# Transformer block: attention with gating mixer, then gated feed-forward in seven products

A Trainium2 kernel in raw Bass, and a series of changes to it. Each change is traced through the code, then its result is given.

The kernel runs one block over 2048 rows in 16 tiles of 128: a first pass for attention and a spatial gate, a second (`tile2`) for the output projection, the residual and the feed-forward norm, then 22 `group` passes for the gated feed-forward and a down-projection loop. Each engine has its own instruction stream, and hand-placed semaphores carry all ordering between them. In a group, TensorE forms seven products per half `n` in the four banks of `GU[u]`, with each operand split into a high and a low part. Scalar copies and applies tanh, Vector combines the products through `u2`, `u3` and `v22`, and GpSimd, outside the groups, handles powers and late residual adds. PSUM is shared over time: `S` takes the transposes of `h2n` during `tile2` and is half of `GU[1]` in the groups, while `quarters` collects the transposed tiles that SP stores to `h2_d`.

## The inputs

The reference program's inputs, by name, type and shape:

~~~text
x: float32 [1, 2048, 1024]
norm_mix_pre: float32 [1, 1024]
norm_mix_post: float32 [1, 1024]
w_in: float32 [1, 1024, 1792]
attn_sinks: float32 [1, 8]
sgu_ln_g: float32 [1, 512]
sgu_ln_b: float32 [1, 512]
sgu_w: float32 [1, 4, 128, 128]
sgu_b: float32 [1, 4, 128]
norm_out_attn: float32 [1, 512]
norm_out_sgu: float32 [1, 512]
w_out: float32 [1, 1024, 1024]
norm_ffn_pre: float32 [1, 1024]
norm_ffn_post: float32 [1, 1024]
w_gate: float32 [1, 1024, 2816]
w_up: float32 [1, 1024, 2816]
w_down: float32 [1, 2816, 1024]
~~~

## The kernel

This version passes the check below. Parts that the changes do not touch are left out, as marked.

~~~python
import numpy as np
import concourse.bass as bass
from concourse import mybir
F32 = mybir.dt.float32
F32R = mybir.dt.float32r
BF16 = mybir.dt.bfloat16
ALU = mybir.AluOpType
ACT = mybir.ActivationFunctionType
AX_X = mybir.AxisListType.X
P = 128
SEQ, D = 2048, 1024
KD = D // P
TILES = SEQ // P
HD, NH, KVH = 64, 8, 2
PAIRS = NH // KVH
AW = NH * HD
SW = 512
SG = SW // P
CH = 64
QKV = AW + 2 * KVH * HD
WIN = QKV + 2 * SW
DFF = 2816
BLK = 1024
NB = SEQ // BLK
BT = BLK // P
BP = BT // 2
GW = 256
NG = DFF // GW
GROUPS = NB * NG
HK = KD // 2
Q = HK * P
RAWS = 6
A11, A12, A22, L1, L2, L3, L4 = range(7)
B12, B22, B11, B21, R3, R1, R2, R4 = range(8)
UP_PRODUCTS = [(A11, B11), (L1, R1), (L2, R2), (L3, R3), (A12, B21), (L4, B22), (A22, R4)]
DOWN_PRODUCTS = [A11, L2, L3, A22, L1, L4, A12]
EPS = 1e-6
NEG = -1e30
def build_kernel(nc, x, x_t, w_in, w_out, w_gu, w_dn, gain_in, gain_out, post_mix, pre_ffn,
                 post_ffn, sinks, ln_g, ln_b, sgu_wt, sgu_bt, rope, out):
    mix_d = nc.dram_tensor("mix_d", (SEQ, D), F32).ap()
    x1_d = nc.dram_tensor("x1_d", (SEQ, D), F32).ap()
    h2_d = nc.dram_tensor("h2_d", (NB, P, BP, 7, Q), F32).ap()
    act_d = nc.dram_tensor("act_d", (NB, P, 7, BP, NG, P), F32).ap()
    KB = 1024
    START = 1152
    def at(name, kb, shape, dt=F32):
        return nc.alloc_sbuf_tensor_at(name, [P] + list(shape), dt, offset=START + int(kb * KB))
# ... lines 49 to 118 left out
    def small(name, *shape):
        t = at(name, place[0], shape)
        place[0] += (4 * int(np.prod(shape)) + 31) // 32 * 32 / KB
        return t
# ... lines 123 to 138 left out
    T0 = nc.alloc_psum_tensor("T0", [P, 512], F32)
    T1 = nc.alloc_psum_tensor("T1", [P, 512], F32)
    S = nc.alloc_psum_tensor("S", [P, 2, 512], F32)
    ZA = nc.alloc_psum_tensor("ZA", [P, 2, 512], F32)
    ZB = nc.alloc_psum_tensor("ZB", [P, 2, 512], F32)
    T = [T0, T1]
    M = [ZA, ZB]
    GU = [[T0[:, :], T1[:, :], ZA[:, 0, :], ZA[:, 1, :]], [ZB[:, 0, :], ZB[:, 1, :], S[:, 0, :], S[:, 1, :]]]
    DN = [T0[:, :], T1[:, :]]
    sem = nc.alloc_semaphore
    def pair(name):
        return [sem(f"{name}{i}") for i in range(2)]
# ... lines 151 to 181 left out
    v22_done, v12_done, v21_done = sem("v22_done"), sem("v12_done"), sem("v21_done")
    th_done, sil_done, act_done, act_sums, act_out = sem("th_done"), sem("sil_done"), sem("act_done"), sem("act_sums"), sem("act_out")
    tb_in, tb_sub_in = [sem(f"tb_in{i}") for i in range(4)], pair("tb_sub_in")
    tb_sum, tb_hi_done, tb_split = sem("tb_sum"), sem("tb_hi_done"), sem("tb_split")
# ... lines 186 to 192 left out
    def rows(t):
        return bass.ds(t * P, P)
    def flat(ap):
        return ap.rearrange("p a n -> p (a n)")
    def chunk(c):
        return slice(c * P, (c + 1) * P)
    def passed(e, name):
        e.sem_inc(name, 1)
    def final_tile(f):
        return 2 * f + 1 if f < TILES // 2 else 2 * f - TILES
    def add_x1(e, f):
        t = final_tile(f)
        e.wait_ge(x1r_in[f % 2], 16 * (f // 2 + 1))
        e.wait_ge(yf_done, f + 1)
        e.tensor_tensor(y[:, t, :], y[:, t, :], x1r[f % 2][:, :], ALU.add).then_inc(out_done, 1)
    def use_q(k):
        return 2 * k
    def use_p(k):
        return 2 * k + 1
    def over_tiles(e, body):
        body(0, 0, 0, 0, True)
        body(0, 1, 1, 0, True)
        with e.Fori(1, TILES // 2 - 1) as j:
            for par in range(2):
                body(j, par, 2, 0, True)
        body(TILES // 2 - 1, 0, 2, 0, False)
        body(TILES // 2 - 1, 1, 2, 1, False)
    def over_groups(e, body):
        for b in range(NB):
            body(b * NG, b, True, False)
            with e.Fori(1, NG - 1) as g:
                body(b * NG + g, b, False, False)
            body(b * NG + NG - 1, b, False, True)
    PIECES = [(c, wq_hi, wq_lo, slice(0, QKV)) for c in range(KD)] + \
             [(c, wg_hi, wg_lo, slice(QKV, WIN)) for c in range(KD)]
    def piece(i):
        c, hi, lo, w = PIECES[i]
        return c, w, wraw[i % RAWS][:, 0:w.stop - w.start], hi[:, c, :], lo[:, c, :]
    block = nc.Block()
    with block:
        @block.sync
        def _(e):
# ... lines 235 to 250 left out
            for m in (2, 3):
                e.wait_ge(ssx_done, m - 1)
                e.dma_start(xt[m % 2][:, :], x[m * P:(m + 1) * P, :]).then_inc(x_in[m % 2], 16)
            def tile(k, par, more, ahead=True):
                if more:
                    e.wait_ge(ssx_done, k + 3)
# ... lines 257 to 263 left out
            with e.Fori(0, TILES // 2 - 2) as j:
                for par in range(2):
                    tile(j * 2 + par, par, True)
            for k in range(TILES - 4, TILES - 2):
                tile(k, k % 2, False)
# ... lines 269 to 285 left out
            def load_mix(k, par):
                e.wait_ge(mixT_full, 2 * k - 2)
                e.dma_start(mixin[par][:, :], mix_d[rows(k), :]).then_inc(mix_in[par], 16)
            def h2_store(j):
                e.wait_ge(sums_done, 4 * j + 4)
                e.dma_start(h2_d[j // BP, :, j % BP, :, :], quarters[:, 1:8, :]).then_inc(h2_out, 16)
            def load_s(b, i):
                e.dma_start(s_raw[i][:, :, :], h2_d[b, :, :, UP_PRODUCTS[i][0], :]).then_inc(s_in[i], 16)
            def load_t(n):
                if n >= 2:
                    e.wait_ge(prod_done, 7 * n - 8)
                e.dma_start(t_raw[n % 2][:, 0:4, :], w_gu[n // 2 % NG, n % 2, :, :, :]).then_inc(t_in[n % 2], 16)
            def act_store(g):
                e.wait_ge(act_sums, 4 * g + 4)
                e.dma_start(act_d[g // NG, :, :, :, g % NG, :].rearrange("p s t n -> p (s t) n"),
                            ac[:, 1:8, :].rearrange("p s (t n) -> p (s t) n", n=P)).then_inc(act_out, 16)
            def tile2(k):
                j, par = k // 2, k % 2
                if k + 3 < TILES:
                    load_mix(k + 3, 1 - par)
                if k == TILES - 1:
                    e.wait_ge(mm2_full, TILES)
                    load_t(1)
                    load_s(0, 5)
                    load_s(0, 6)
                e.wait_ge(x1_done, k + 1)
                e.dma_start(x1_d[rows(k), :], xres[par][:, :]).then_inc(x1_out[par], 16)
                if k:
                    if k == TILES - 2:
                        e.wait_ge(wout_half, 1)
                        load_s(0, 3)
                        load_s(0, 4)
                    if par == 0:
                        h2_store(j - 1)
                    if k < TILES - 1:
                        e.wait_ge(h2n_done, k)
                        e.wait_ge(x1_out[1 - par], 16 * (j + par))
                        e.dma_start(xres[1 - par][:, :], x[rows(k + 1), :]).then_inc(xres_in[1 - par], 16)
            for k in range(TILES):
# ... lines 325 to 353 left out
            def load_tb(i, kh, nh, c):
                e.dma_start(tb_raw[i % 2][:, half[c], :], w_dn[kh, nh, :, half[c], :]).then_inc(tb_in[i % 2 * 2 + c], 16)
            def load_sub(i, kh, nh, c):
                e.dma_start(tb_sub[i % 2][:, half[c], :], w_dn[kh, nh, :, half[c], :]).then_inc(tb_sub_in[c], 16)
# ... lines 358 to 363 left out
            def load_x1(f):
                if f >= 2:
                    e.wait_ge(out_done, f - 1)
                e.dma_start(x1r[f % 2][:, :], x1_d[rows(final_tile(f)), :]).then_inc(x1r_in[f % 2], 16)
            def store_out(f):
                t = final_tile(f)
                e.wait_ge(out_done, f + 1)
                e.dma_start(out[rows(t), :], y[:, t, :]).then_inc(out_stored, 16)
# ... lines 372 to 378 left out
            for it in range(7 * TILES // 2):
# ... lines 380 to 406 left out
                if i == 4 and m == 2:
                    for p in range(2):
                        e.wait_ge(x1_out[p], 8 * TILES)
                    load_x1(0)
                    load_x1(1)
# ... lines 412 to 425 left out
        def _(e):
# ... lines 427 to 435 left out
            def rstd_x(m, par):
                e.wait_ge(msx_ready, m + 1)
                e.tensor_tensor(rstdx[:, par:par + 1], msx[:, par:par + 1], mhalf[:, 0:1],
                                ALU.pow).then_inc(rstdx_ready, 1)
            def tile(j, par, before, last, ahead):
# ... lines 441 to 446 left out
                e.tensor_tensor(qrot[:, :].rearrange("p (i kv d) -> p kv i d", kv=KVH, d=HD),
                                ropeA[:, 0:AW].rearrange(qv, kv=KVH, d=HD),
                                ropeB[:, 0:AW].rearrange(qv, kv=KVH, d=HD), ALU.add).then_inc(rot_done, 1)
                e.tensor_tensor(krot[:, :], ropeA[:, AW:AW + P], ropeB[:, AW:AW + P],
                                ALU.add).then_inc(rot_done, 1)
                if not before:
                    e.wait_ge(consts, 16 * 7)
# ... lines 454 to 460 left out
                    e.wait_ge(gel_done, k + 1)
                    rstd_x(k + 2, par)
                e.wait_ge(vhat_done, k + 1)
                e.tensor_tensor(vn1[:, :], vhat[:, :], lng[:, :], ALU.mult).then_inc(vn1_done, 1)
                if before:
                    e.wait_ge(g_full, k)
                e.wait_ge(vn1_done, k + 1)
                e.tensor_tensor(vn[:, :], vn1[:, :], lnb[:, :], ALU.add).then_inc(vn_ready, 1)
                e.wait_ge(ms2_ready, k + 1)
                e.tensor_tensor(rs2[:, :], ms2[:, :], mhalf[:, 0:2], ALU.pow).then_inc(rs2_ready, 1)
            rstd_x(0, 0)
            rstd_x(1, 1)
            over_tiles(e, tile)
            def tile2(j, par, before, last, ahead):
                k = 2 * j + par
                e.wait_ge(msm_ready, k + 1)
                e.tensor_tensor(rstdm[:, par:par + 1], msm[:, par:par + 1], mhalf[:, 0:1],
                                ALU.pow).then_inc(rstdm_ready, 1)
                e.wait_ge(msy_ready, k + 1)
                e.tensor_tensor(rstdy[:, par:par + 1], msy[:, par:par + 1], mhalf[:, 0:1],
                                ALU.pow).then_inc(rstdy_ready, 1)
            tile2(0, 0, 0, 0, True)
            tile2(0, 1, 1, 0, True)
            with e.Fori(1, TILES // 2 - 2) as j:
                for par in range(2):
                    tile2(j, par, 2, 0, True)
            for par in range(2):
                tile2(TILES // 2 - 2, par, 2, 0, True)
            tile2(TILES // 2 - 1, 0, 2, 0, False)
            tile2(TILES // 2 - 1, 1, 2, 1, False)
            e.wait_ge(ssy_done, TILES)
            for f in range(TILES):
                e.wait_ge(msf_ready, f + 1)
                if f >= 2:
                    e.wait_ge(yf_done, f - 1)
                e.tensor_tensor(rstdf[:, f % 2:f % 2 + 1], msf[:, f % 2:f % 2 + 1], mhalf[:, 0:1],
                                ALU.pow).then_inc(rstdf_ready, 1)
                if f < TILES - 1:
                    add_x1(e, f)
        @block.scalar
        def _(e):
            def stats_x(m, j, par):
                e.wait_ge(x_in[par], 16 * (j + 1))
                e.activation(squares1[:, :], xt[par][:, :], ACT.Square,
                             accum_out=ssx[:, par:par + 1]).then_inc(ssx_done, 1)
                e.wait_ge(ssx_done, m + 1)
                e.activation(msx[:, par:par + 1], ssx[:, par:par + 1], ACT.Copy, scale=1.0 / D,
                             bias=EPS).then_inc(msx_ready, 1)
            def h_hi(j, par):
                e.wait_ge(hT_in[par], 16 * j + 16)
                e.activation(hT_hi[par][:, :], hT_raw[par][:, :], ACT.Copy).then_inc(h_hi_done, 1)
            def tile(j, par, before, last, ahead):
                k = 2 * j + par
# ... lines 514 to 577 left out
            over_tiles(e, tile)
            def quarter_copies(k, j, odd, first=False):
                if not (odd or first):
                    e.wait_ge(h2_out, 16 * j)
                for i in range(2):
                    e.wait_ge(h2T_full, 2 * k + i + 1)
                    e.activation(quarters[:, (0, 3)[i] if odd else 1 + i, :], S[:, i, :], ACT.Copy)\
                        .then_inc(quarter_done, 1)
            def tile2(j, par, before, last, ahead, split=0):
                k = 2 * j + par
                if not last and before:
                    mix_hi(k + 1, 1 - par)
                if split == 4:
                    s_hi_part(0, 3)
                    s_hi_part(0, 4)
                if split == 1:
                    s_hi_part(0, 0)
                if split == 2:
                    s_hi_part(0, 1)
                    s_hi_part(0, 2)
                if split == 3:
                    t_hi_parts(0, 0)
                e.wait_ge(mm2_full, k + 1)
                e.activation(squares2[:, :], flat(M[par][:, :, :]), ACT.Square,
                             accum_out=ssm[:, par:par + 1]).then_inc(ssm_done, 1)
                e.wait_ge(ssm_done, k + 1)
                e.activation(msm[:, par:par + 1], ssm[:, par:par + 1], ACT.Copy, scale=1.0 / D,
                             bias=EPS).then_inc(msm_ready, 1)
                if before:
                    quarter_copies(k - 1, j, par == 0, before == 1)
                e.wait_ge(x1_done, k + 1)
                e.activation(squares2[:, :], xres[par][:, :], ACT.Square,
                             accum_out=ssy[:, par:par + 1]).then_inc(ssy_done, 1)
                e.wait_ge(ssy_done, k + 1)
                e.activation(msy[:, par:par + 1], ssy[:, par:par + 1], ACT.Copy, scale=1.0 / D,
                             bias=EPS).then_inc(msy_ready, 1)
            def s_hi_part(b, i):
                e.wait_ge(s_in[i], 16 * b + 16)
                e.activation(s_hi[i][:, :, :], s_raw[i][:, :, :], ACT.Copy).then_inc(s_hi_done, 1)
            def t_hi_parts(n, u):
                e.wait_ge(t_in[u], 8 * (n - u) + 16)
                if not isinstance(n, int) or n >= 2:
                    e.wait_ge(prod_done, 7 * n - 8)
                e.activation(t_hi[u][:, 0:3, :], t_raw[u][:, 1:4, :], ACT.Copy).then_inc(t_hi_done, 1)
                e.wait_ge(tsum_done, 4 * n + 2)
                e.activation(t_hi[u][:, 3:5, :], t_raw[u][:, 4:6, :], ACT.Copy).then_inc(t_hi_done, 1)
                e.wait_ge(tsum_done, 4 * n + 4)
                e.activation(t_hi[u][:, 5:7, :], t_raw[u][:, 6:8, :], ACT.Copy).then_inc(t_hi_done, 1)
            tile2(0, 0, 0, 0, True)
            tile2(0, 1, 1, 0, True)
            with e.Fori(1, TILES // 2 - 2) as j:
                for par in range(2):
                    tile2(j, par, 2, 0, True)
            for k in range(TILES - 4, TILES - 1):
                tile2(k // 2, k % 2, 2, 0, True, k - TILES + 5)
            tile2(TILES // 2 - 1, 1, 2, 1, False, 4)
            def copies(n, u):
                e.wait_ge(prod_done, 7 * n + 1)
                if not isinstance(n, int) or n:
                    e.wait_ge(u2_done, n)
                e.activation(p1[:, :], GU[u][0], ACT.Copy).then_inc(pcopy_done, 1)
                e.wait_ge(prod_done, 7 * n + 2)
                if not isinstance(n, int) or n:
                    e.wait_ge(v22_done, n)
                e.activation(p5[:, :], GU[u][1], ACT.Copy).then_inc(pcopy_done, 1)
            def tanh(i, src):
                e.activation(th[i][:, :], src, ACT.Tanh, scale=0.5).then_inc(th_done, 1)
            def group(g, b, first, last):
                n = 2 * g
                if first and b == 0:
                    e.wait_ge(h2n_done, TILES)
                if first and b:
                    for i in range(4, 7):
                        s_hi_part(b, i)
                copies(n, 0)
                if first and b == 0:
                    s_hi_part(0, 5)
                    s_hi_part(0, 6)
                    for p in range(2):
                        e.wait_ge(x1_out[p], 8 * TILES)
                t_hi_parts(n + 1, 1)
                if first and b == 0:
                    quarter_copies(TILES - 1, 0, True)
                e.wait_ge(v22_done, n + 1)
                if not (first and b == 0):
                    e.wait_ge(sil_done, 4 * g - 1)
                tanh(0, v22[:, :])
                e.wait_ge(prod_done, 7 * n + 5)
                if not (first and b == 0):
                    e.wait_ge(sil_done, 4 * g)
                tanh(1, GU[0][0])
                e.wait_ge(v12_done, n + 1)
                e.wait_ge(sil_done, 4 * g + 1)
                tanh(0, v12[:, :])
                e.wait_ge(v21_done, n + 1)
                e.wait_ge(sil_done, 4 * g + 2)
                tanh(1, v21[:, :])
                copies(n + 1, 1)
                if not (last and b + 1 == NB):
                    t_hi_parts(n + 2, 0)
                if last and b + 1 < NB:
                    for i in range(4):
                        s_hi_part(b + 1, i)
            over_groups(e, group)
            half = [slice(0, 6), slice(6, NG)]
            def tb_hi_part(i, c):
                e.activation(tb_hi[i % 2][:, half[c], :], tb_raw[i % 2][:, half[c], :], ACT.Copy).then_inc(tb_hi_done, 1)
# ... lines 685 to 708 left out
            for it in range(7 * TILES // 2):
# ... lines 710 to 714 left out
                if m in (5, 6 if i else 7) and i < 6:
                    c = m // 6
                    if i == 0:
                        e.wait_ge(tb_sum, 3 + 3 * c)
                    elif i < 4:
                        e.wait_ge(tb_sum, (8, 12, 14)[i - 1] - 1 + c)
                    else:
# ... lines 722 to 734 left out
        def _(e):
# ... lines 736 to 739 left out
            def rope_products(m, par):
                e.wait_ge(zqkv_full, m + 1)
                if not isinstance(m, int) or m:
                    e.wait_ge(rot_done, 2 * m)
                e.wait_ge(rstdx_ready, m + 1)
# ... lines 745 to 756 left out
            def tile(j, par, before, last, ahead):
# ... lines 758 to 771 left out
                if not before:
                    e.wait_ge(consts, 16 * 7)
                    e.tensor_scalar(first_q, first_q, pbias[0:CH, 0:1], None, ALU.add).then_inc(masked, 1)
                    e.wait_ge(masked, 1)
                e.tensor_reduce(mraw[:, :], S[:, :, :].rearrange("p a (h n) -> p (a h) n", n=P), AX_X,
# ... lines 777 to 788 left out
                e.wait_ge(mv_done, k + 1)
                e.tensor_scalar(varm[:, :], mv[:, 1:2], EPS, None, ALU.add).then_inc(var_ready, 1)
                if last:
                    wout_lo_parts(2, 3)
# ... lines 793 to 797 left out
                e.wait_ge(exp_done, 9 * k + 9)
                e.tensor_tensor(dtot[:, :], den[:, :], esink[:, :], ALU.add).then_inc(dtot_done, 1)
                e.wait_ge(dtot_done, k + 1)
                e.reciprocal(rden[:, :], dtot[:, :]).then_inc(rden_done, 1)
# ... lines 802 to 811 left out
                for g in range(SG):
                    ins = e.scalar_tensor_tensor(out=sB[:, chunk(g)], in0=S[:, 1, chunk(g)], scalar=sgub[:, g:g + 1],
                                                 in1=gel[:, chunk(g)], op0=ALU.add, op1=ALU.mult)
                ins.then_inc(sB_done, 1)
                e.wait_ge(pv_done, k + 1)
# ... lines 817 to 851 left out
            def pair_sums(j):
                e.wait_ge(quarter_done, 4 * j + 4)
                q = quarters
                if not isinstance(j, int) or j:
                    e.wait_ge(h2_out, 16 * j)
                e.tensor_tensor(q[:, 4, :], q[:, 0, :], q[:, 3, :], ALU.add).then_inc(sums_done, 1)
                e.tensor_tensor(q[:, 6, :], q[:, 1, :], q[:, 0, :], ALU.subtract).then_inc(sums_done, 1)
                e.wait_ge(sums_done, 4 * j + 1)
# ... lines 860 to 862 left out
            def tile2(j, par, before, last, ahead, split=0):
                k = 2 * j + par
                if not last and before:
                    mix_lo(k + 1, 1 - par)
                if split == 4:
                    s_lo_part(0, 3)
                    s_lo_part(0, 4)
                if split == 1:
                    s_lo_part(0, 0)
                if split == 2:
                    s_lo_part(0, 1)
                    s_lo_part(0, 2)
                if split == 3:
                    t_sums(0, 0)
                    t_lo_parts(0, 0)
                e.wait_ge(rstdm_ready, k + 1)
                e.scalar_tensor_tensor(out=ytmp[:, :], in0=flat(M[par][:, :, :]), scalar=rstdm[:, par:par + 1],
                                       in1=postm[:, :], op0=ALU.mult, op1=ALU.mult).then_inc(y_done, 1)
                e.wait_ge(xres_in[par], 16 * (j + 1))
                e.wait_ge(y_done, k + 1)
                e.tensor_tensor(xres[par][:, :], ytmp[:, :], xres[par][:, :], ALU.add).then_inc(x1_done, 1)
                if before:
                    if par == 0:
                        pair_sums(j - 1)
                    e.wait_ge(h2T_full, 2 * k)
                e.wait_ge(rstdy_ready, k + 1)
                e.scalar_tensor_tensor(out=h2n[:, :], in0=xres[par][:, :], scalar=rstdy[:, par:par + 1],
                                       in1=pref[:, :], op0=ALU.mult, op1=ALU.mult).then_inc(h2n_done, 1)
            def s_lo_part(b, i):
                e.wait_ge(s_hi_done, 7 * b + i + 1)
                e.tensor_tensor(s_lo[i][:, :, :], s_raw[i][:, :, :], s_hi[i][:, :, :].bitcast(F32),
                                ALU.subtract).then_inc(s_split, 1)
            def t_sums(n, u):
                t = t_raw[u]
                e.wait_ge(t_in[u], 8 * (n - u) + 16)
                e.tensor_tensor(t[:, R3, :], t[:, B22, :], t[:, B12, :], ALU.subtract).then_inc(tsum_done, 1)
                e.tensor_tensor(t[:, R1, :], t[:, B12, :], t[:, B11, :], ALU.subtract).then_inc(tsum_done, 1)
                e.wait_ge(tsum_done, 4 * n + 2)
                e.tensor_tensor(t[:, R2, :], t[:, B22, :], t[:, R1, :], ALU.subtract).then_inc(tsum_done, 1)
                if not isinstance(n, int) or n >= 2:
                    e.wait_ge(prod_done, 7 * n - 7)
                e.wait_ge(tsum_done, 4 * n + 3)
                e.tensor_tensor(t[:, R4, :], t[:, B21, :], t[:, R2, :], ALU.subtract).then_inc(tsum_done, 1)
            def t_lo_parts(n, u):
                e.wait_ge(tsum_done, 4 * n + 4)
                for c, (first, end) in enumerate(((1, 4), (4, 6), (6, 8))):
                    e.wait_ge(t_hi_done, 3 * n + c + 1)
                    e.tensor_tensor(t_lo[u][:, first:end, :], t_raw[u][:, first:end, :],
                                    t_hi[u][:, first - 1:end - 1, :].bitcast(F32), ALU.subtract).then_inc(t_split, 1)
            tile2(0, 0, 0, 0, True)
            tile2(0, 1, 1, 0, True)
            with e.Fori(1, TILES // 2 - 2) as j:
                for par in range(2):
                    tile2(j, par, 2, 0, True)
            for k in range(TILES - 4, TILES - 1):
                tile2(k // 2, k % 2, 2, 0, True, k - TILES + 5)
            tile2(TILES // 2 - 1, 1, 2, 1, False, 4)
            def chain(n, u, g):
                e.wait_ge(prod_done, 7 * n + 3)
                e.wait_ge(pcopy_done, 2 * n + 1)
                e.tensor_tensor(u2[:, :], GU[u][2], p1[:, :], ALU.add).then_inc(u2_done, 1)
                e.wait_ge(prod_done, 7 * n + 4)
                e.wait_ge(u2_done, n + 1)
                if not isinstance(n, int) or n:
                    e.wait_ge(v22_done, n)
                e.tensor_tensor(u3[:, :], GU[u][3], u2[:, :], ALU.add).then_inc(u3_done, 1)
                e.wait_ge(pcopy_done, 2 * n + 2)
                e.wait_ge(u3_done, n + 1)
                if u:
                    e.wait_ge(sil_done, 4 * g + 1)
                elif not isinstance(g, int) or g:
                    e.wait_ge(act_done, 4 * g - 3)
                e.tensor_tensor(v22[:, :], u3[:, :], p5[:, :], ALU.add).then_inc(v22_done, 1)
            def upper(n, u):
                e.wait_ge(prod_done, 7 * n + 6)
                e.tensor_tensor(v12[:, :], GU[u][1], u2[:, :], ALU.add).then_inc(v12_done, 1)
            def lower(n, u):
                e.wait_ge(prod_done, 7 * n + 7)
                e.tensor_tensor(v21[:, :], GU[u][3], u2[:, :], ALU.add).then_inc(v21_done, 1)
            def silu(count, slot, i, src):
                e.wait_ge(th_done, count)
                e.scalar_tensor_tensor(out=sil[:, slot, :], in0=th[i][:, :], scalar=1.0, in1=src,
                                       op0=ALU.add, op1=ALU.mult).then_inc(sil_done, 1)
            def gated(slot, src):
                e.scalar_tensor_tensor(out=ac[:, slot, :], in0=sil[:, slot, :], scalar=0.5, in1=src,
                                       op0=ALU.mult, op1=ALU.mult).then_inc(act_done, 1)
            def gated_start(g):
                e.wait_ge(sil_done, 4 * g + 4)
                e.wait_ge(v22_done, 2 * g + 2)
                gated(3, v22[:, :])
                e.wait_ge(prod_done, 14 * g + 12)
                gated(1, GU[1][0])
            def upper_end(g):
                upper(2 * g + 1, 1)
                e.wait_ge(v12_done, 2 * g + 2)
                gated(2, v12[:, :])
            def gated_end(g):
                e.wait_ge(v21_done, 2 * g + 2)
                gated(0, v21[:, :])
                e.wait_ge(act_done, 4 * g + 4)
                e.tensor_tensor(ac[:, 4, :], ac[:, 0, :], ac[:, 3, :], ALU.add).then_inc(act_sums, 1)
                e.tensor_tensor(ac[:, 6, :], ac[:, 1, :], ac[:, 0, :], ALU.subtract).then_inc(act_sums, 1)
                e.wait_ge(act_sums, 4 * g + 1)
                e.tensor_tensor(ac[:, 5, :], ac[:, 4, :], ac[:, 1, :], ALU.subtract).then_inc(act_sums, 1)
                e.wait_ge(act_sums, 4 * g + 3)
                e.tensor_tensor(ac[:, 7, :], ac[:, 2, :], ac[:, 5, :], ALU.subtract).then_inc(act_sums, 1)
            def group(g, b, first, last):
                n = 2 * g
                begin, switch, final = first and b == 0, last and b + 1 < NB, last and b + 1 == NB
                if first and not begin:
                    s_lo_part(b, 5)
                    s_lo_part(b, 6)
                    e.wait_ge(v21_done, n)
                elif not begin:
                    lower(n - 1, 1)
                    gated_end(g - 1)
                if not first:
                    t_sums(n + 1, 1)
                chain(n, 0, g)
                if begin:
                    s_lo_part(0, 5)
                    s_lo_part(0, 6)
                if first:
                    t_sums(n + 1, 1)
                t_lo_parts(n + 1, 1)
                if begin:
                    pair_sums(TILES // 2 - 1)
                if first and not begin:
                    gated_end(g - 1)
                if begin:
                    e.wait_ge(h2T_full, 2 * TILES)
                    e.wait_ge(x1_done, TILES)
                else:
                    e.wait_ge(act_done, 4 * g)
                silu(4 * g + 1, 3, 0, v22[:, :])
                silu(4 * g + 2, 1, 1, GU[0][0])
                upper(n, 0)
                silu(4 * g + 3, 2, 0, v12[:, :])
                lower(n, 0)
                silu(4 * g + 4, 0, 1, v21[:, :])
                if not final:
                    t_sums(n + 2, 0)
                chain(n + 1, 1, g)
                if not final:
                    t_lo_parts(n + 2, 0)
                else:
                    tb_lo_part(0, 0)
                    tb_lo_part(0, 1)
                    sb_lo_part(0)
                if switch:
                    s_lo_part(b + 1, 0)
                    s_lo_part(b + 1, 1)
                if begin:
                    e.wait_ge(h2_out, 8 * TILES)
                else:
                    e.wait_ge(act_out, 16 * g)
                gated_start(g)
                if switch:
                    s_lo_part(b + 1, 2)
                    s_lo_part(b + 1, 3)
                upper_end(g)
                if switch:
                    lower(n + 1, 1)
                    s_lo_part(b + 1, 4)
# ... lines 1027 to 1034 left out
            def sb_lo_part(it):
                e.wait_ge(sb_hi_done, it + 1)
                e.tensor_tensor(sb_lo[it % 2][:, :, :], sb_raw[it % 2][:, :, :], sb_hi[it % 2][:, :, :].bitcast(F32),
                                ALU.subtract).then_inc(sb_split, 1)
            over_groups(e, group)
            def tb_sums(i, c, op):
                e.tensor_tensor(tb_raw[i % 2][:, half[c], :], tb_raw[i % 2][:, half[c], :],
                                tb_sub[i % 2][:, half[c], :], op).then_inc(tb_sum, 1)
            def add_back(c, n):
# ... lines 1044 to 1046 left out
                e.tensor_tensor(tb_raw[1][:, half[c], :], tb_raw[1][:, half[c], :],
                                (tb_hi, tb_lo)[n][0][:, half[c], :].bitcast(F32), ALU.add).then_inc(tb_sum, 1)
            def tb_work(i, m):
                if i == 0 and m in (2, 3):
# ... lines 1051 to 1065 left out
                if i == 2 and m in (0, 1):
                    e.wait_ge(dn_done, TILES)
                    e.tensor_tensor(tb_raw[1][:, half[m], :], tb_hi[1][:, half[m], :].bitcast(F32),
                                    tb_lo[1][:, half[m], :].bitcast(F32), ALU.add).then_inc(tb_sum, 1)
                if i == 2 and m in (3, 4):
                    e.wait_ge(tb_sub_in[m - 3], 48)
# ... lines 1072 to 1076 left out
            def drain(it):
# ... lines 1078 to 1086 left out
                if i == 1:
                    ins = e.tensor_tensor(even[:, high], dn, even[:, low], ALU.add)
                if i == 2:
                    ins = e.tensor_tensor(odd[:, high], dn, even[:, high], ALU.add)
                if i == 3:
                    ins = e.tensor_tensor(odd[:, low], dn, odd[:, high], ALU.add)
                if i == 4:
                    e.tensor_tensor(odd[:, high], dn, odd[:, high], ALU.add)
                if i in (4, 5):
                    ins = e.tensor_tensor(even[:, high], dn, even[:, high], ALU.add)
                if i == 6:
                    ins = e.tensor_tensor(even[:, low], dn, even[:, low], ALU.add)
                ins.then_inc(y_added, 1)
            def weigh(half):
                e.wait_ge(yf_done, TILES - 1)
                e.tensor_tensor(postf[:, half], y[:, TILES - 2, half], postf[:, half], ALU.mult).then_inc(tail_done, 1)
# ... lines 1103 to 1127 left out
            e.scalar_tensor_tensor(out=msf[:, 1:2], in0=ssl[:, 0:1], scalar=1.0 / D, in1=msl[:, :],
                                   op0=ALU.mult, op1=ALU.add).then_inc(msf_ready, 1)
            e.wait_ge(x1r_in[1], 8 * TILES)
            e.wait_ge(rstdf_ready, TILES)
            for c, half in enumerate((slice(512, D), slice(0, 512))):
                e.wait_ge(tail_done, c + 1)
                e.scalar_tensor_tensor(out=y[:, TILES - 2, half], in0=postf[:, half], scalar=rstdf[:, 1:2],
                                       in1=x1r[1][:, half], op0=ALU.mult, op1=ALU.add).then_inc(out_done, 1)
        @block.tensor
        def _(e):
# ... lines 1138 to 1159 left out
            def mix_transposes(k, j, par):
                e.wait_ge(mix_in[par], 16 * (j + 1))
                if not isinstance(k, int) or k:
                    e.wait_ge(mixT_split, 2 * k)
                for i in range(2):
# ... lines 1165 to 1175 left out
            def tile(j, par, before, last, ahead):
# ... lines 1177 to 1203 left out
                for i in range(PAIRS):
                    for half, keys in enumerate((kA[par], kB)):
                        for kv in range(KVH):
                            r = slice(kv * HD, (kv + 1) * HD)
                            ins = e.matmul(S[half * CH:(half + 1) * CH, kv, chunk(i)],
                                           qT[r, i * P + half * CH:i * P + (half + 1) * CH], keys[r, :],
                                           start=True, stop=True)
                ins.then_inc(s_full, 1)
                if not last:
# ... lines 1213 to 1225 left out
                for g in range(SG):
                    ins = e.matmul(S[:, 1, chunk(g)], sgu_w[:, g, :], vn[:, chunk(g)], start=True, stop=True)
                ins.then_inc(g_full, 1)
                e.wait_ge(t_drained[0], use_p(k) + 1)
                e.wait_ge(t_drained[1], use_p(k) + 1)
                e.wait_ge(v_done, 3 * k + 3)
                for h in range(NH):
                    kv = h // PAIRS
                    for half, vals in enumerate((vA[par], vB)):
                        ins = e.matmul(S[half * CH:(half + 1) * CH, 0, h * HD:(h + 1) * HD],
                                       probsT[:, h * P + half * CH:h * P + (half + 1) * CH],
                                       vals[:, kv * HD:(kv + 1) * HD], start=True, stop=True)
                ins.then_inc(pv_done, 1)
            e.wait_ge(pool_consts, 5)
# ... lines 1240 to 1243 left out
            def h2_transposes(k, first=False):
                e.wait_ge(h2n_done, k + 1)
                if not first:
                    e.wait_ge(quarter_done, 2 * k)
                for i in range(2):
                    for c in range(4):
                        ins = e.transpose(S[:, i, chunk(c)], h2n[:, chunk(4 * i + c)], ident[:, :])
                    ins.then_inc(h2T_full, 1)
            def tile2(j, par, before, last, ahead):
                k = 2 * j + par
                if not last:
                    mix_transposes(k + 1, j + par, 1 - par)
                e.wait_ge(mixT_split, 2 * k + 2)
                if before == 2:
                    e.wait_ge(y_done, k - 1)
                if before == 0:
                    ins = first_products(KD // 2, KD)
                elif last:
                    for c in range(KD):
                        for a in range(2):
                            w = slice(a * 512, (a + 1) * 512)
                            ins = three(M[par][:, a, :], mixT_hi[par][:, chunk(c)], mixT_lo[par][:, chunk(c)],
                                        wout_hi[:, c, w], wout_lo[:, c, w], c == 0, c == KD - 1)
                        if c == KD // 2 - 1:
                            ins.then_inc(wout_half, 1)
                else:
                    for a in range(2):
                        for c in range(KD):
                            w = slice(a * 512, (a + 1) * 512)
                            ins = three(M[par][:, a, :], mixT_hi[par][:, chunk(c)], mixT_lo[par][:, chunk(c)],
                                        wout_hi[:, c, w], wout_lo[:, c, w], c == 0, c == KD - 1)
                ins.then_inc(mm2_full, 1)
                if before:
                    if before == 1:
                        e.wait_ge(aO_done, TILES)
                    h2_transposes(k - 1, before == 1)
            over_tiles(e, tile2)
            def up_half(n, g, u, first, begin):
                for i, (s, t) in enumerate(UP_PRODUCTS):
                    if not begin and i == 0:
                        e.wait_ge((sil_done, act_done)[u], 4 * g - 2)
                    if not begin and i in (1, 3):
                        e.wait_ge((v12_done, v21_done)[i // 2], n - 1)
                    if i < 3:
                        e.wait_ge(t_split, 3 * n + i + 1)
                    if first and u == 0:
                        e.wait_ge(s_split, 7 * (0 if begin else 1) + i + 1)
                    if begin and i == 0 and u:
                        e.wait_ge(y_done, TILES)
                    if begin and i == 2:
                        if u:
                            e.wait_ge(quarter_done, 2 * TILES)
                        else:
                            e.wait_ge(y_done, TILES - 1)
                    if i in (4, 5):
                        e.wait_ge(pcopy_done, 2 * n + i - 3)
                    if i == 6:
                        e.wait_ge(u3_done, n + 1)
                    bank = GU[u][i if i < 4 else (0, 1, 3)[i - 4]]
                    for k in range(HK):
                        w = slice(k * P, (k + 1) * P)
                        hi, lo = t_hi[u][:, t - 1, w], t_lo[u][:, t, w]
                        e.matmul(bank, hi, s_hi[i][:, :, w], start=i < 4 and k == 0, stop=False, skip_group_check=True)
                        e.matmul(bank, hi, s_lo[i][:, :, w], start=False, stop=False, skip_group_check=True)
                        ins = e.matmul(bank, lo, s_hi[i][:, :, w], start=False, stop=k == HK - 1, skip_group_check=True)
                    ins.then_inc(prod_done, 1)
                    if begin and u == 0 and i == 5:
                        h2_transposes(TILES - 1)
            def group(g, b, first, last):
                begin = first and b == 0
                up_half(2 * g, g, 0, first, begin)
                up_half(2 * g + 1, g, 1, first, begin)
            for b in range(NB):
                group(b * NG, b, True, False)
                with e.Fori(1, NG) as g:
                    group(b * NG + g, b, False, False)
            def down(it, par, first):
                e.wait_ge(sb_split, it + 1)
                if not first:
                    e.wait_ge(y_added, it - 1)
                for k in range(NG):
                    ins = three(DN[par], sb_hi[par][:, k, :], sb_lo[par][:, k, :], tb_hi_of[:, k, :],
                                tb_lo_of[:, k, :], k == 0, k == NG - 1)
                ins.then_inc(dn_done, 1)
            e.wait_ge(sil_done, 4 * GROUPS)
            for i in range(7):
                tb_hi_of, tb_lo_of = tb_hi[i % 2], tb_lo[i % 2]
                e.wait_ge(tb_split, 2 * i + 2)
                if i == 0:
                    down(0, 0, True)
                    down(1, 1, True)
                with e.Fori(1 if i == 0 else 0, TILES // 4) as j:
                    for par in range(2):
# ... lines 1337 to 1342 left out
def kernel(x, norm_mix_pre, norm_mix_post, w_in, attn_sinks, sgu_ln_g, sgu_ln_b, sgu_w, sgu_b,
# ... lines 1344 to 1346 left out
    def cols(*v):
        return np.concatenate([np.asarray(a)[0] for a in v]).reshape(KD, P).T
    def quads(w):
        w = np.asarray(w)[0].reshape(2, HK, P, NG, 2, P).transpose(3, 2, 0, 4, 1, 5)
        return np.stack([w[:, :, a, b] for a, b in ((0, 1), (1, 1), (0, 0), (1, 0))], axis=2)
    def bcast(v):
        return np.broadcast_to(np.asarray(v)[0], (P, np.asarray(v).shape[1]))
# ... lines 1354 to 1366 left out
    args = {n: nc.dram_tensor(n, a.shape, mybir.dt.from_np(a.dtype), kind="ExternalInput").ap()
            for n, a in arrays.items()}
    out = nc.dram_tensor("out", (SEQ, D), F32, kind="ExternalOutput").ap()
# ... lines 1370 to 1373 left out
~~~

## The check

Each version is built for the chip and then run in the instruction-level simulator with its race detector on. The run must end, and the outputs must be finite and agree with the reference within bounds. A version can fail by a data race (a PSUM bank conflict among them), a semaphore race, a deadlock, NaN or inf, wrong values, a read of memory that it has not written, or a refusal by the build. The simulator fills memory that was never written with NaN and refuses most reads of bytes that still belong to an earlier tile.

## Change 1, to the kernel above

~~~diff
--- before.py
+++ after.py
@@ -479,6 +479,17 @@
                 e.wait_ge(msy_ready, k + 1)
                 e.tensor_tensor(rstdy[:, par:par + 1], msy[:, par:par + 1], mhalf[:, 0:1],
                                 ALU.pow).then_inc(rstdy_ready, 1)
+            def corner(n, g, u):
+                e.wait_ge(pcopy_done, 2 * n + 2)
+                e.wait_ge(u3_done, n + 1)
+                if u:
+                    e.wait_ge(sil_done, 4 * g + 1)
+                elif not isinstance(g, int) or g:
+                    e.wait_ge(act_done, 4 * g - 3)
+                e.tensor_tensor(v22[:, :], u3[:, :], p5[:, :], ALU.add).then_inc(v22_done, 1)
+            def group(g, b, first, last):
+                for u in range(2):
+                    corner(2 * g + u, g, u)
             tile2(0, 0, 0, 0, True)
             tile2(0, 1, 1, 0, True)
             with e.Fori(1, TILES // 2 - 2) as j:
@@ -489,6 +500,7 @@
             tile2(TILES // 2 - 1, 0, 2, 0, False)
             tile2(TILES // 2 - 1, 1, 2, 1, False)
             e.wait_ge(ssy_done, TILES)
+            over_groups(e, group)
             for f in range(TILES):
                 e.wait_ge(msf_ready, f + 1)
                 if f >= 2:
@@ -653,11 +665,10 @@
                 if first and b == 0:
                     s_hi_part(0, 5)
                     s_hi_part(0, 6)
+                    quarter_copies(TILES - 1, 0, True)
                     for p in range(2):
                         e.wait_ge(x1_out[p], 8 * TILES)
                 t_hi_parts(n + 1, 1)
-                if first and b == 0:
-                    quarter_copies(TILES - 1, 0, True)
                 e.wait_ge(v22_done, n + 1)
                 if not (first and b == 0):
                     e.wait_ge(sil_done, 4 * g - 1)
@@ -917,7 +928,7 @@
             for k in range(TILES - 4, TILES - 1):
                 tile2(k // 2, k % 2, 2, 0, True, k - TILES + 5)
             tile2(TILES // 2 - 1, 1, 2, 1, False, 4)
-            def chain(n, u, g):
+            def chain(n, u):
                 e.wait_ge(prod_done, 7 * n + 3)
                 e.wait_ge(pcopy_done, 2 * n + 1)
                 e.tensor_tensor(u2[:, :], GU[u][2], p1[:, :], ALU.add).then_inc(u2_done, 1)
@@ -926,13 +937,6 @@
                 if not isinstance(n, int) or n:
                     e.wait_ge(v22_done, n)
                 e.tensor_tensor(u3[:, :], GU[u][3], u2[:, :], ALU.add).then_inc(u3_done, 1)
-                e.wait_ge(pcopy_done, 2 * n + 2)
-                e.wait_ge(u3_done, n + 1)
-                if u:
-                    e.wait_ge(sil_done, 4 * g + 1)
-                elif not isinstance(g, int) or g:
-                    e.wait_ge(act_done, 4 * g - 3)
-                e.tensor_tensor(v22[:, :], u3[:, :], p5[:, :], ALU.add).then_inc(v22_done, 1)
             def upper(n, u):
                 e.wait_ge(prod_done, 7 * n + 6)
                 e.tensor_tensor(v12[:, :], GU[u][1], u2[:, :], ALU.add).then_inc(v12_done, 1)
@@ -978,7 +982,7 @@
                     gated_end(g - 1)
                 if not first:
                     t_sums(n + 1, 1)
-                chain(n, 0, g)
+                chain(n, 0)
                 if begin:
                     s_lo_part(0, 5)
                     s_lo_part(0, 6)
@@ -1002,7 +1006,7 @@
                 silu(4 * g + 4, 0, 1, v21[:, :])
                 if not final:
                     t_sums(n + 2, 0)
-                chain(n + 1, 1, g)
+                chain(n + 1, 1)
                 if not final:
                     t_lo_parts(n + 2, 0)
                 else:
~~~

The change moves the `v22` add and its waits from `chain` to a GpSimd loop over the groups, and puts the last `quarter_copies` ahead of the `x1_out` waits. Two things are to be checked: whether `v22`, `u3` and `p5` are each overwritten only after their last readers on other engines, and whether the last `quarter_copies` can get `h2T_full` from work already released.

`v22` is read by `tanh(0, v22[:, :])`, by `silu(4 * g + 1, 3, 0, v22[:, :])` behind that tanh's `th_done`, and by `gated(3, v22[:, :])`. `corner` with `u` 1 waits for `sil_done` 4g + 1, that silu; with `u` 0 it waits for `act_done` 4g - 3, the first `gated` of group g - 1, slot 3. `chain` waits for `v22_done` n before rewriting `u3`, and `copies` does before rewriting `p5`, so the add for n - 1 has read both. `T0`, `T1`, `S`, `ZA` and `ZB` fill all eight PSUM banks, so these operands lie in SBUF; the Trainium skill's "PSUM — Partial Sum Buffer" bars GpSimd only from PSUM.

`h2T_full` is 30 after `tile2`. The last `h2_transposes` follows product 5, which needs `pcopy_done` 2 and `s_split` 6. `copies(n, 0)` and `s_hi_part(0, 5)` precede the moved call on Scalar, and Vector reaches `s_lo_part(0, 5)` after `chain(n, 0)`, which needs products 0 to 3. `h2n_done` 16 and `quarter_done` 30 come from `tile2`. Nothing here needs the `x1_out` waits or `t_hi_parts`, so 31 and 32 arrive.

Verdict: it passes the check.

Result: the version passed the check.

## Change 2, on top of change 1

~~~diff
--- before.py
+++ after.py
@@ -1311,7 +1311,7 @@
                         e.matmul(bank, hi, s_lo[i][:, :, w], start=False, stop=False, skip_group_check=True)
                         ins = e.matmul(bank, lo, s_hi[i][:, :, w], start=False, stop=k == HK - 1, skip_group_check=True)
                     ins.then_inc(prod_done, 1)
-                    if begin and u == 0 and i == 5:
+                    if begin and u == 0 and i == 3:
                         h2_transposes(TILES - 1)
             def group(g, b, first, last):
                 begin = first and b == 0
~~~

The change issues the last `h2_transposes` after product 3 of the first `up_half` instead of after product 5. Two things are to be checked: whether the `h2n_done` and `quarter_done` counts it waits for are reached without products 4 to 6, and whether `S` holds the transposes untouched until the last `quarter_copies`, now ahead of the `x1_out` waits, has read both banks.

`h2_transposes(TILES - 1)` waits for `h2n_done` 16 and `quarter_done` 30. Vector's `tile2` for tile 15 gives the sixteenth `h2n_done`, needing `h2T_full` 30 and `rstdy_ready` 16. Scalar's `tile2` calls `quarter_copies` for tiles 0 to 14, two increments each: 30. Both engines do this before entering `group`. Products 0 to 3 need only `t_split` 3, `s_split` 4 and `y_done` 15, all from `tile2` code too, so neither count rests on products 4 to 6.

Products 4, 5 and 6 of half 0 go to `GU[0]` entries 0, 1 and 3: `T0`, `T1` and `ZA[:, 1, :]`. Products 0 and 1 of half 1 go to `ZB`. The next write to `S` is product 2 of half 1, into `S[:, 0, :]`, behind `e.wait_ge(quarter_done, 2 * TILES)`; product 3, into `S[:, 1, :]`, follows it on the same engine. The count 32 needs both copies of the last `quarter_copies`, one per bank. That call waits for 31 and 32 of `h2T_full` and, within `group`, follows only the `h2n_done` wait, `copies(n, 0)` and two `s_hi_part` calls, so `S` stays intact until read.

Verdict: it passes the check.

Result: the version passed the check.

## Change 3, to the kernel above

~~~diff
--- before.py
+++ after.py
@@ -1307,7 +1307,7 @@
                         e.matmul(bank, hi, s_lo[i][:, :, w], start=False, stop=False, skip_group_check=True)
                         ins = e.matmul(bank, lo, s_hi[i][:, :, w], start=False, stop=k == HK - 1, skip_group_check=True)
                     ins.then_inc(prod_done, 1)
-                    if begin and u == 0 and i == 5:
+                    if begin and u == 0 and i == 3:
                         h2_transposes(TILES - 1)
             def group(g, b, first, last):
                 begin = first and b == 0
~~~

The change moves `h2_transposes(TILES - 1)` in the first `up_half` from after product 5 to after product 3. Two things are to be checked: whether its writes to `S` leave intact the partial sums and written bits of the `GU[0]` banks that products 4 to 6 add to, and whether its waits on `h2n_done` and `quarter_done` are met by work that needs no later product.

`h2_transposes` writes only `S[:, i, chunk(c)]`. Products 4 to 6 use `start=i < 4 and k == 0`, which is false, so they add to what products 0, 1 and 3 left in `T0`, `T1` and `ZA[:, 1, :]`. The five PSUM tensors are 2, 2, 4, 4 and 4 KiB per partition and fill all 16 KiB, so each begins on a bank boundary and `S` owns two whole banks. By the Trainium skill's "PSUM — Partial Sum Buffer", a starting write clears written bits only in the 2 KiB bank that holds its output. The bits and sums in the `GU[0]` banks survive the transposes.

The waits are `h2n_done` 16 and `quarter_done` 2 × 15 = 30. Vector's `tile2` raises `h2n_done` once for each of 16 tiles; Scalar's `tile2` makes 15 `quarter_copies` calls of two copies. Both loops stand before `over_groups(e, group)` on their engines and wait for no `prod_done` of products 4 to 6. The transposes proceed, and half 1 rewrites `S` only from product 2 on, behind `quarter_done` 32, when the last copies have read it.

Verdict: it passes the check.

Result: the version passed the check.
